# A change to a kernel

A Trainium2 kernel in Tile for eight cores. Each change is traced through the code before it is run; then its result is given, and at the end why.

## The inputs

From the reference program:

~~~python
D_MODEL = 2048
BATCH = 1
SEQ = 512
DEPTH = 1
HEAD_DIM = 128
N_HEADS = D_MODEL // HEAD_DIM
N_FOX_HEADS = N_HEADS // 2
N_NSA_HEADS = N_HEADS - N_FOX_HEADS
NSA_GROUP = 4
NSA_KV_HEADS = N_NSA_HEADS // NSA_GROUP
D_MIX = (N_FOX_HEADS + N_NSA_HEADS) * HEAD_DIM
CMP_BLOCK = 32
CMP_STRIDE = 16
SLC_BLOCK = 64
SLC_TOPK = 16
WINDOW = 512
Q_BLOCK = 128
D_FF = -(-8 * D_MODEL // (3 * 256)) * 256
RMS_EPS = 1e-6
NEG_INF = -1e30
FORCE_SCORE = 1e9
FOX_W = N_FOX_HEADS * HEAD_DIM
NSA_W = N_NSA_HEADS * HEAD_DIM
KV_W = NSA_KV_HEADS * HEAD_DIM
IN_SPLITS = (FOX_W, FOX_W, FOX_W, N_FOX_HEADS, NSA_W, KV_W, KV_W, KV_W, KV_W, KV_W, KV_W, 3 * N_NSA_HEADS)
IN_WIDTH = sum(IN_SPLITS)
kernel_name = "hybrid_fox_nsa_parallel_heads"
_drawn_inputs = setup_float32
def setup_float32(seed: int = 0) -> dict:
    key = jax.random.key(0)
    ks = jax.random.split(key, 20)
    f32 = jnp.float32
    nrm = lambda k, shape, s: jax.random.normal(k, shape, f32) * s
    gain = lambda k, shape: 1.0 + 0.02 * jax.random.normal(k, shape, f32)
    L = DEPTH
    return {
        "x": nrm(ks[0], (BATCH, SEQ, D_MODEL), 1.0),
        "attn_norm": gain(ks[1], (L, D_MODEL)),
        "w_in": nrm(ks[2], (L, D_MODEL, IN_WIDTH), D_MODEL ** -0.5),
        "fox_forget_bias": 3.0 + 0.5 * jax.random.normal(ks[3], (L, N_FOX_HEADS), f32),
        "fox_q_norm": gain(ks[4], (L, HEAD_DIM)),
        "fox_k_norm": gain(ks[5], (L, HEAD_DIM)),
        "nsa_q_norm": gain(ks[6], (L, HEAD_DIM)),
        "cmp_k_norm": gain(ks[7], (L, HEAD_DIM)),
        "slc_k_norm": gain(ks[8], (L, HEAD_DIM)),
        "win_k_norm": gain(ks[9], (L, HEAD_DIM)),
        "cmp_pos_k": nrm(ks[10], (L, CMP_BLOCK, HEAD_DIM), 0.02),
        "cmp_pos_v": nrm(ks[11], (L, CMP_BLOCK, HEAD_DIM), 0.02),
        "cmp_w_k": nrm(ks[12], (L, CMP_BLOCK, HEAD_DIM, HEAD_DIM), (CMP_BLOCK * HEAD_DIM) ** -0.5),
        "cmp_w_v": nrm(ks[13], (L, CMP_BLOCK, HEAD_DIM, HEAD_DIM), (CMP_BLOCK * HEAD_DIM) ** -0.5),
        "w_out": nrm(ks[14], (L, D_MIX, D_MODEL), D_MIX ** -0.5),
        "ffn_norm": gain(ks[15], (L, D_MODEL)),
        "w_gate": nrm(ks[16], (L, D_MODEL, D_FF), D_MODEL ** -0.5),
        "w_up": nrm(ks[17], (L, D_MODEL, D_FF), D_MODEL ** -0.5),
        "w_down": nrm(ks[18], (L, D_FF, D_MODEL), D_FF ** -0.5),
    }
def setup_float32(seed=0):
    import zlib
    import numpy as np
    out = dict(_drawn_inputs(seed))
    spreads = {}
    factors = {'attn_norm': 4.775,
     'fox_q_norm': 8.0,
     'fox_k_norm': 8.0,
     'nsa_q_norm': 8.0,
     'cmp_k_norm': 8.0,
     'slc_k_norm': 8.0,
     'win_k_norm': 8.0,
     'cmp_pos_k': 31.684,
     'cmp_pos_v': 25.34,
     'ffn_norm': 3.953}
    for name, (base, spread) in spreads.items():
        noise = np.random.default_rng([zlib.crc32(name.encode()), seed]).standard_normal(out[name].shape)
        drawn = base * np.exp(spread * noise) if base else spread * noise
        out[name] = __import__('jax').numpy.asarray(drawn.astype(out[name].dtype))
    for name, factor in factors.items():
        out[name] = (out[name] * factor).astype(out[name].dtype)
    return out
def setup_inputs():
    return {k: jnp.asarray(v).astype(jnp.bfloat16) for k, v in setup_float32(0).items()}
~~~

## The kernel

This version passes the check below. Parts that the changes do not touch are left out, as marked.

~~~python
import numpy as np
import concourse.bass as bass
from concourse import mybir
BF = mybir.dt.bfloat16
F32 = mybir.dt.float32
F16 = mybir.dt.float16
I32 = mybir.dt.int32
ACT = mybir.ActivationFunctionType
ALU = mybir.AluOpType
AX = mybir.AxisListType
G8 = [list(range(8))]
NEG = -1e30
EPS = 1e-6
SC = 128.0 ** -0.5
NT = 4
# ... lines 16 to 27 left out
def kernel(tc, ins, outs):
# ... lines 29 to 43 left out
    with (
        tc.sbuf_pool(name="cst", bufs=1) as cst,
        tc.sbuf_pool(name="wts", bufs=1) as wts,
        tc.sbuf_pool(name="act", bufs=1) as actp,
        tc.sbuf_pool(name="wk", bufs=2) as wk,
        tc.psum_pool(name="ps_mm", bufs=3) as ps_mm,
        tc.psum_pool(name="ps_s", bufs=2) as ps_s,
        tc.psum_pool(name="ps_t", bufs=2) as ps_t,
        tc.psum_pool(name="ps_o", bufs=1) as ps_o,
    ):
        nc.scalar.preload_act_table_set("natural_log_exp_and_others")
        ld = nc.sync.dma_start
        vec = cst.tile([128, 128], BF, name="vec")
        vec2 = cst.tile([128, 128], BF, name="vec2")
        xb = [actp.tile([128, 2048], BF, name=f"xb{t}", tag=f"xb{t}") for t in range(NT)]
        win = {n: wts.tile([128, 16, c], BF, name="win_" + n, tag="win_" + n) for n, c in
               (("kv", 128), ("kh", 68), ("qn", 128), ("kf", 128), ("qf", 128), ("vf", 128))}
        wout = wts.tile([128, 16, 256], BF, name="wout")
        wg = [wts.tile([128, 4, 704], BF, name=f"wg{i}") for i in range(4)]
        wx = wts.tile([128, 16, 128], BF, name="wx")
        wc = wts.tile([128, 2, 4, 128], BF, name="wc")
        xown = actp.tile([128, NT, 256], BF, name="xown")
        tab = cst.tile([128, 8], F32, name="tab")
        slope = tab[:, 0:1]
        fbias = cst.tile([128, 1], BF, name="fbias")
        nc.vector.memset(vec[:], 0.0)
        nc.vector.memset(vec2[:], 0.0)
        ld(out=vec[0:16, :], in_=ins["attn_norm"][0].rearrange("(k p) -> k p", p=128))
        def wpiece(name, c0, off, n, k0=0, k1=16):
            with nc.allow_non_contiguous_dma(reason="narrow gate columns"):
                return ld(out=win[name][:, k0:k1, c0:c0 + n], in_=w_in[:, k0:k1, bass.ds(off, n)])
        lds = []
        def load_x(t):
            lds.append(ld(out=xb[t][:], in_=x_d[t * 128:(t + 1) * 128, :]))
        for t in range(NT):
            load_x(t)
        for k0 in (0, 8):
            lds.append(wpiece("kv", 0, pid * 128 + (pid + 2) // 8 * 256 + 4104, 128, k0, k0 + 8))
        ld(out=tab[:], in_=tab_d[bass.ds(pid, 1), :].partition_broadcast(128))
        for i, n in enumerate(["fox_q_norm", "fox_k_norm", "nsa_q_norm", "cmp_k_norm", "slc_k_norm", "win_k_norm"]):
            ld(out=vec2[16 + i:17 + i, :], in_=ins[n][0:1, :])
        ld(out=vec2[22:24, :], in_=ins["ffn_norm"][0].rearrange("(k p) -> k p", p=128)[bass.ds(pid * 2, 2), :])
        ld(out=vec2[32:36, :], in_=ins["cmp_pos_k"][0])
        ld(out=vec2[36:40, :], in_=ins["cmp_pos_v"][0])
        lds.append(wpiece("kh", 0, pid * 64 + pid // 4 * 256 + 4872, 64))
        wpiece("kh", 64, pid + 3072, 1)
        wpiece("kh", 65, pid * 3 + 5640, 3)
        ld(out=fbias[:], in_=ins["fox_forget_bias"][0:1, bass.ds(pid, 1)].partition_broadcast(128))
        for k0 in (0, 8):
            lds.append(wpiece("qn", 0, pid * 128 + 3080, 128, k0, k0 + 8))
# ... lines 94 to 99 stand in the diff
        lds.append(ld(out=wout[:, 0:8], in_=ins["w_out"][0].rearrange("(k p) c -> p k c", p=128)[:, 0:8]))
        lds.append(ld(out=wout[:, 8:16], in_=ins["w_out"][0].rearrange("(k p) c -> p k c", p=128)[:, 8:16]))
        lds.append(ld(out=xown[:], in_=x_d.rearrange("(t p) c -> p t c", p=128)[:, :, bass.ds(pid * 256, 256)]))
# ... lines 103 to 115 stand in the diff
                wdn.append(actp.tile([128, 2048], BF, name=f"wdn{k}", tag=WD[k]))
            else:
                wdn.append(wts.tile([128, 2048], BF, name=f"wdn{k}", tag="win_" + WD[k]))
            lds.append(ld(out=wdn[k][0:n_, :], in_=ins["w_down"][0][k * 128:k * 128 + n_, :]))
        def chain_loads():
            for a, b in zip(lds[3:], lds):
                tc.add_manual_dep(a.ins, b.ins.name, mybir.DependencyInfo(mybir.DependencyClass.Sync, mybir.DependencyReason.DATA),
                                  reason="few loads in flight")
        ones = cst.tile([128, 128], F32, name="ones")
        nc.vector.memset(ones[:], 1.0)
        zero = cst.tile([128, 128], F32, name="zero")
        nc.vector.memset(zero[:], 0.0)
        identf = cst.tile([128, 128], F32, name="identf")
        nc.gpsimd.affine_select(out=identf[:], in_=ones[:], compare_op=ALU.is_equal, fill=0.0, base=0,
                                pattern=[[-1, 128]], channel_multiplier=1)
        ident = cst.tile([128, 128], BF, name="ident")
        nc.vector.tensor_copy(ident[:], identf[:])
        ident16 = cst.tile([128, 128], F16, name="ident16")
        nc.vector.tensor_copy(ident16[:], identf[:])
        epst = cst.tile([128, 1], F32, name="epst")
        nc.vector.memset(epst[:], EPS)
        ones_bf = cst.tile([128, 128], BF, name="ones_bf")
        nc.vector.memset(ones_bf[:], 1.0)
# ... lines 139 to 142 left out
        def exchange(dst, src, repeat=None, rearrange=None):
            with tc.collective(replica_groups=G8, shared_outs=[dst], sems=1) as cc:
                (recv,) = cc.sems
                inc = cc.remote_dma_broadcast_einops(dst, src, remote_sem=recv, repeat=repeat, rearrange=rearrange)
                cc.wait_inc(recv, inc, acquire=[dst])
        def rstd(dst, ms_in, scale):
            p, n = dst.shape[0], dst.shape[-1]
            tmp = wk.tile([128, 32], F32, name="rs_tmp")
            nc.scalar.activation(tmp[0:p, 0:n], ms_in, ACT.Ln, bias=epst[0:p], scale=scale)
            nc.scalar.activation(dst, tmp[0:p, 0:n], ACT.Exp, scale=-0.5)
        gT = cst.tile([128, 128], F32, name="gT")
        def gains(v, c0, c1):
            gps = ps_t.tile([128, 1024], BF, name="tp")
            nc.tensor.transpose(gps[:, 0:128], v[:], ident[:])
            nc.vector.tensor_copy(gT[:, c0:c1], gps[:, c0:c1])
        xT = [actp.tile([128, 16, 128], F16, name=f"xT{t}", tag=f"xT{t}") for t in range(NT)]
        hxs = {}
        def stats(t):
            hxs[t] = wk.tile([128, 2048], F16, name="hx", tag="hx")
            ssx = wk.tile([128, 2], F32, name="ssx")
            nc.scalar.activation(hxs[t][:], xb[t][:], ACT.Square, accum_out=ssx[:, 0:1])
# ... lines 164 to 166 left out
        def scale(t, rx):
            nc.vector.tensor_scalar(out=hxs[t][:], in0=xb[t][:], scalar1=rx[:], scalar2=None, op0=ALU.mult)
        def xpose(t, i):
            tp = ps_t.tile([128, 1024], F16, name="tp")
# ... lines 171 to 174 left out
        def xevac(t, i, tp, act=False):
# ... lines 176 to 178 left out
            else:
                nc.vector.tensor_tensor(out=xT[t][:, i * 8:i * 8 + 8, :], in0=tp[:].rearrange("p (a b) -> p a b", a=8),
                                        in1=gT[:, i * 8:i * 8 + 8].unsqueeze(2).to_broadcast([128, 8, 128]), op=ALU.mult)
        hT = {n: actp.tile([128, 512], F16, name=n + "T") for n in ("qf", "kf", "qn", "ks", "kw")}
        vf = actp.tile([128, NT, 128], F16, name="vf")
        vnsa = actp.tile([128, NT, 2, 128], F16, name="vnsa")
        kvp = actp.tile([128, 512], F16, name="kvp")
        kvall = actp.tile([128, 8, 512], F16, name="kvall")
        khp = actp.tile([128, NT, 64], F16, name="khp")
        khall = actp.tile([128, 8, NT, 64], F16, name="khall", tag="khall")
        fb = actp.tile([128, 512], F32, name="fb")
        z = actp.tile([128, NT, 4], F32, name="z")
        gates = actp.tile([128, NT, 3], F32, name="gates")
        kcT = actp.tile([128, 32], F16, name="kcT")
        vcT = actp.tile([128, 128], F16, name="vcT")
        nc.vector.memset(vcT[:], 0.0)
        vc = actp.tile([128, 128], F16, name="vc")
        pc = actp.tile([128, NT, 128], F16, name="pc")
        nc.vector.memset(pc[:], 0.0)
        oT = [actp.tile([128, 2, 128], F16, name=f"oT{t}") for t in range(NT)]
        x1 = [actp.tile([128, 256], F32, name=f"x1_{t}") for t in range(NT)]
        pay = [actp.tile([128, 258], BF, name=f"pay{t}") for t in range(NT)]
        fin = [actp.tile([128, 256], BF, name=f"fin{t}") for t in range(NT)]
        oall, x1all = {}, {}
        ut = cst.tile([128, 128], F32, name="ut")
        nc.gpsimd.affine_select(out=ut[:], in_=ones[:], compare_op=ALU.is_ge, fill=0.0, base=0,
                                pattern=[[1, 128]], channel_multiplier=-1)
        trib = cst.tile([128, 128], BF, name="trib")
        nc.gpsimd.affine_select(out=trib[:], in_=zero[:], compare_op=ALU.is_ge, fill=NEG, base=0,
                                pattern=[[-1, 128]], channel_multiplier=1)
        kpos = cst.tile([128, 512], F32, name="kpos")
        nc.gpsimd.iota(kpos[:], pattern=[[1, 512]], base=0, channel_multiplier=0, allow_small_or_imprecise_dtypes=True)
        abias = cst.tile([128, 512], F32, name="abias")
        cb0 = cst.tile([128, 32], F32, name="cb0")
        cbias = cst.tile([128, NT, 32], F32, name="cbias")
        gqk = cst.tile([128, 3], F32, name="gqk")
        gkv = cst.tile([128, 3], F32, name="gkv")
        def late_consts():
            gains(vec2, 16, 40)
            nc.vector.tensor_copy(gqk[:], gT[:, 16:19])
            nc.vector.tensor_scalar(out=gqk[:, 0:1], in0=gT[:, 16:17], scalar1=SC, scalar2=None, op0=ALU.mult)
            nc.vector.tensor_scalar(out=gqk[:, 2:3], in0=gT[:, 18:19], scalar1=SC, scalar2=None, op0=ALU.mult)
            nc.vector.scalar_tensor_tensor(out=gkv[:, 0:1], in0=gT[:, 20:21], scalar=tab[:, 1:2], in1=tab[:, 3:4], op0=ALU.mult, op1=ALU.add)
            nc.vector.scalar_tensor_tensor(out=gkv[:, 1:2], in0=gT[:, 21:22], scalar=tab[:, 2:3], in1=gkv[:, 0:1], op0=ALU.mult, op1=ALU.add)
        def bias_consts():
            nc.vector.tensor_scalar(out=abias[:], in0=kpos[:], scalar1=slope, scalar2=None, op0=ALU.mult)
            nc.gpsimd.affine_select(out=abias[:, 384:512], in_=abias[:, 384:512], compare_op=ALU.is_ge, fill=NEG, base=0,
                                    pattern=[[-1, 128]], channel_multiplier=1)
            nc.vector.tensor_scalar(out=cb0[:], in0=kpos[:, 0:32], scalar1=slope, scalar2=16.0, op0=ALU.mult, op1=ALU.mult)
# ... lines 228 to 251 stand in the diff
            nc.vector.tensor_copy(kh[:], ps[0:68, :])
            tp = ps_s.tile([128, 512], F32, name="s")
            for t in range(NT):
                nc.tensor.transpose(tp[:, t * 68:(t + 1) * 68], kh[:, t * 128:(t + 1) * 128], identf[0:68, 0:68])
            tv = tp[:, 0:272].rearrange("p (t c) -> p t c", t=NT)
# ... lines 257 to 269 stand in the diff
            nc.scalar.activation(y[:, 1, :], y[:, 0, :], ACT.Abs)
            nc.scalar.activation(y[:, 2, :], y[:, 1, :], ACT.Exp, scale=-1.0)
            nc.scalar.activation(y[:, 3, :], y[:, 2, :], ACT.Ln, bias=onec[:])
            lf = wk.tile([128, NT], F32, name="lf")
            nc.vector.scalar_tensor_tensor(out=lf[:], in0=y[:, 0, :], scalar=0.0, in1=y[:, 3, :], op0=ALU.min, op1=ALU.subtract)
            cps = ps_s.tile([128, 512], F32, name="s")
            for t in range(NT):
                lfb = wk.tile([128, 128], F32, name="lfb")
                nc.vector.tensor_scalar(out=lfb[:], in0=ones[:], scalar1=lf[:, t:t + 1], scalar2=-1.0, op0=ALU.mult, op1=ALU.mult)
                nc.tensor.matmul(cps[:, t * 128:(t + 1) * 128], lhsT=lfb[:], rhs=ut[:], start=True, stop=True)
            nc.vector.tensor_copy(fb[:, 0:128], cps[:, 0:128])
            for t in range(1, NT):
                nc.vector.tensor_scalar(out=fb[:, t * 128:(t + 1) * 128], in0=cps[:, t * 128:(t + 1) * 128],
                                        scalar1=fb[:, t * 128 - 1:t * 128], scalar2=None, op0=ALU.add)
            ge = wk.tile([128, NT, 3], F32, name="ge")
            nc.scalar.activation(ge[:], z[:, :, 1:4], ACT.Exp, scale=-1.0)
            nc.vector.tensor_scalar(out=ge[:], in0=ge[:], scalar1=1.0, scalar2=None, op0=ALU.add)
            nc.vector.reciprocal(gates[:], ge[:])
        def kv_prep():
            kv = kvall[:].rearrange("p (j g) f -> p j g f", g=2)
            nc.vector.tensor_copy(hT["ks"][:], kv[:, 2, bass.ds(grp_v, 1), :].rearrange("p o f -> p (o f)"))
            nc.scalar.copy(hT["kw"][:], kv[:, 3, bass.ds(grp_a, 1), :].rearrange("p o f -> p (o f)"))
        def v_prep():
            kh = khall[:].rearrange("p (i g h) t d -> p i g h t d", i=2, g=2)
            for i in range(2):
                nc.vector.tensor_copy(vnsa[:, :, i, :].rearrange("p t (h d) -> p h t d", h=2),
                                      kh[:, i, bass.ds(grp_v, 1)].rearrange("p o h t d -> p (o h) t d"))
        def compress():
            sel = actp.tile([128, 2, 4, 2, 31], F16, name="sel")
            kflat = kvall[:].rearrange("p r f -> p (r f)")
            cps = ps_o.tile([128, 512], F32, name="o")
            cpay = actp.tile([128, 2, 62], F32, name="cpay")
            for j in range(2):
                for g in range(2):
                    nc.vector.tensor_tensor(out=sel[:, j, :, g, :].rearrange("p i n -> p n i"), in0=kflat[:, bass.ds(pid_v * 4 + 512 * (2 * j + g), 496)].rearrange("p (n s) -> p n s", s=16)[:, :, 0:4],
                                            in1=gT[:, 32 + 4 * j:36 + 4 * j].unsqueeze(1).to_broadcast([128, 31, 4]), op=ALU.add)
# ... lines 306 to 312 left out
        def compress_send(cpay):
            exchange(call[:], cpay[:], repeat="R p j n -> S p R j n")
        def compress_norm():
            raw = wk.tile([128, 2, 31], F32, name="craw", bufs=1)
            cv = call[:].rearrange("p r j (g n) -> p j g n r", g=2)
            for j in range(2):
                nc.vector.reduce_sum(raw[:, j, :], cv[:, j, bass.ds(grp_v, 1), :, :].rearrange("p o n r -> p (o n) r"), axis=AX.X)
            sq = wk.tile([128, 31], F32, name="csq", bufs=1)
            nc.vector.tensor_tensor(out=sq[:], in0=raw[:, 0, :], in1=raw[:, 0, :], op=ALU.mult)
            mp = ps_o.tile([128, 512], F32, name="o")
            nc.tensor.matmul(mp[:, 0:31], lhsT=ones[:], rhs=sq[:], start=True, stop=True)
            cr = wk.tile([128, 31], F32, name="crs", bufs=1)
            rstd(cr[:], mp[:, 0:31], 1.0 / 128)
            nc.vector.scalar_tensor_tensor(out=kcT[:, 0:31], in0=raw[:, 0, :], scalar=gT[:, 19:20], in1=cr[:], op0=ALU.mult, op1=ALU.mult)
            nc.vector.tensor_copy(vcT[:, 0:31], raw[:, 1, :])
            tp = ps_t.tile([128, 1024], F16, name="tp")
            nc.tensor.transpose(tp[:, 0:128], vcT[:], ident16[:])
            nc.scalar.copy(vc[:], tp[:, 0:128])
        pTs = {}
        um = {}
        def unit_s(b, t):
            L = 128 * (t + 1)
            qn, kn = {"f": ("qf", "kf"), "s": ("qn", "ks"), "w": ("qn", "kw")}[b]
            S = ps_s.tile([128, 512], F32, name="s")
            nc.tensor.matmul(S[:, 0:L], lhsT=hT[qn][:, t * 128:(t + 1) * 128], rhs=hT[kn][:, 0:L], start=True, stop=(b != "f"))
            if b == "f":
                nc.tensor.matmul(S[:, L - 128:L], lhsT=ident[:], rhs=trib[:], start=False, stop=True)
            bias = fb[:, 0:L] if b == "f" else abias[:, 512 - L:512]
            tb = wk.tile([128, 512], F32, name="sm_t", tag="f32s", bufs=3)
            nm = wk.tile([128, 4], F32, name="sm_n", bufs=4)
            nc.vector.tensor_tensor_reduce(out=tb[:, 0:L], in0=S[:, 0:L], in1=bias, scale=-1.0, scalar=3e38,
                                           op0=ALU.add, op1=ALU.min, accum_out=nm[:, 0:1])
            pe = wk.tile([128, 512], F16, name="sm_p", tag="sm_p", bufs=3)
            nc.scalar.activation(pe[:, 0:L], tb[:, 0:L], ACT.Exp, bias=nm[:, 0:1], scale=-1.0, accum_out=nm[:, 1:2])
            um[b, t] = (nm, pe)
        def unit_p(b, t):
            L = 128 * (t + 1)
            nm, pe = um.pop((b, t))
            nc.vector.reciprocal(nm[:, 2:3], nm[:, 1:2])
            p = wk.tile([128, 512], F16, name="p_hat", tag="p_hat", bufs=3)
            if b == "f":
                nc.vector.tensor_scalar(out=p[:, 0:L], in0=pe[:, 0:L], scalar1=nm[:, 2:3], scalar2=None, op0=ALU.mult)
            else:
                gi = 1 if b == "s" else 2
                nc.vector.tensor_scalar(out=p[:, 0:L], in0=pe[:, 0:L], scalar1=nm[:, 2:3], scalar2=gates[:, t, gi:gi + 1],
                                        op0=ALU.mult, op1=ALU.mult)
            um[b, t] = p
        def unit_t(b, t):
            transposed(um.pop((b, t)), t + 1, (b, t), 0 if b == "s" else 1)
        def transposed(p, nb, key, eng):
            tp = ps_t.tile([128, 1024], F16, name="tp")
            for j in range(nb):
                nc.tensor.transpose(tp[:, j * 128:(j + 1) * 128], p[:, j * 128:(j + 1) * 128], ident16[:])
            pT = actp.tile([128, nb * 128], F16, name="pT_%s_%d" % key)
            if eng == 0:
                nc.vector.tensor_copy(pT[:], tp[:, 0:nb * 128])
# ... lines 369 to 406 stand in the diff
            wp = ps_s.tile([128, 512], F32, name="s")
            n = 0
            for b in range(2):
                for rr in range(8):
                    nc.tensor.matmul(wp[:, 0:256], lhsT=oall[t][:, rr, b, :], rhs=wout[:, b * 8 + rr, :], start=(n == 0), stop=(n == 15))
                    n += 1
            nc.vector.tensor_tensor(out=x1[t][:], in0=wp[:, 0:256], in1=xown[:, t, :], op=ALU.add)
            sq = wk.tile([128, 256], BF, name="sq1")
            st = wk.tile([128, 1], F32, name="st1")
            nc.scalar.activation(sq[:], x1[t][:], ACT.Square, accum_out=st[:])
            nc.vector.tensor_copy(pay[t][:, 256:258].bitcast(F32), st[:])
            xbs[t] = wk.tile([128, 256], BF, name="x1b")
            nc.vector.tensor_copy(xbs[t][:], x1[t][:])
        xbs = {}
        def stage_Wt(t):
            xb = xbs[t]
            tp = ps_t.tile([128, 1024], BF, name="tp")
            for i in range(2):
                nc.tensor.transpose(tp[:, i * 128:(i + 1) * 128], xb[:, i * 128:(i + 1) * 128], ident[:])
            nc.vector.tensor_tensor(out=pay[t][:, 0:256].rearrange("p (a b) -> p a b", a=2),
                                    in0=tp[:, 0:256].rearrange("p (a b) -> p a b", a=2),
                                    in1=gT[:, 22:24].unsqueeze(2).to_broadcast([128, 2, 128]), op=ALU.mult)
            x1all[t] = actp.tile([128, 8, 258], BF, name=f"x1all{t}", tag=f"xb{t}")
            exchange(x1all[t][:].bitcast(I32), pay[t][:].bitcast(I32), repeat="R p f -> S p R f")
        r2s = {}
        def pre(t):
            ms = wk.tile([128, 2], F32, name="ms1")
            st = wk.tile([128, 8], F32, name="st8")
            nc.gpsimd.tensor_copy(st[:], x1all[t][:, :, 256:258].bitcast(F32).rearrange("p r o -> p (r o)"))
            for h in (4, 2, 1):
                nc.gpsimd.tensor_tensor(out=st[:, 0:h], in0=st[:, 0:h], in1=st[:, h:2 * h], op=ALU.add)
            nc.gpsimd.tensor_scalar(out=ms[:, 0:1], in0=st[:, 0:1], scalar1=1.0 / 2048, scalar2=EPS, op0=ALU.mult, op1=ALU.add)
            nc.gpsimd.tensor_tensor(out=ms[:, 1:2], in0=ms[:, 0:1], in1=mhalf[:], op=ALU.pow)
            rb = wk.tile([128, 128], F32, name="rb")
            nc.vector.tensor_scalar(out=rb[:], in0=ones[:], scalar1=ms[:, 1:2], scalar2=None, op0=ALU.mult)
            r2s[t] = rb
        def stage_GU(t, mid=None):
            def mts(ps, w, nm):
                for m in range(nm):
                    for k in range(16):
                        nc.tensor.matmul(ps[:, m * 128:(m + 1) * 128], lhsT=w(k)[:, m * 128:(m + 1) * 128],
                                         rhs=x1all[t][:, k // 2, (k % 2) * 128:(k % 2 + 1) * 128], start=(k == 0), stop=(k == 15))
            hh = wk.tile([128, 6, 128], BF, name="hh")
            pg = mm_tile()
            mts(pg, lambda k: wg[k // 4][:, k % 4, 0:512], 4)
            rp = ps_s.tile([128, 512], F32, name="s")
            nc.tensor.matmul(rp[:, 0:128], lhsT=r2s[t][:], rhs=identf[:], start=True, stop=True)
            r2 = wk.tile([128, 128], F32, name="r2")
            nc.vector.tensor_copy(r2[:], rp[:, 0:128])
            pu = mm_tile()
            mts(pu, lambda k: wu[k // 4][:, k % 4, 0:512], 4)
            px = mm_tile()
            mts(px[:, 0:128], lambda k: wg[k // 4][:, k % 4, 512:640], 1)
            mts(px[:, 128:256], lambda k: wu[k // 4][:, k % 4, 512:640], 1)
            mts(px[:, 256:384], lambda k: wx[:, k, :], 1)
            gs = wk.tile([128, 4, 128], BF, name="gs", tag="sm_p", bufs=3)
            r2b = r2[:].unsqueeze(1).to_broadcast([128, 4, 128])
            nc.vector.tensor_tensor(out=gs[:], in0=pg[:].rearrange("p (a b) -> p a b", a=4), in1=r2b, op=ALU.mult)
            sg = wk.tile([128, 4, 128], BF, name="sg", tag="p_hat", bufs=3)
            nc.scalar.activation(sg[:], gs[:], ACT.Silu)
            us = wk.tile([128, 4, 128], BF, name="us")
            nc.vector.tensor_tensor(out=us[:], in0=pu[:].rearrange("p (a b) -> p a b", a=4), in1=r2b, op=ALU.mult)
            nc.vector.tensor_tensor(out=hh[:, 0:4, :], in0=us[:], in1=sg[:], op=ALU.mult)
            if mid:
                mid()
            xs = wk.tile([128, 3, 128], BF, name="xs")
            nc.vector.tensor_tensor(out=xs[:], in0=px[:, 0:384].rearrange("p (a b) -> p a b", a=3),
                                    in1=r2[:].unsqueeze(1).to_broadcast([128, 3, 128]), op=ALU.mult)
            sx = wk.tile([128, 2, 128], BF, name="sx")
            nc.scalar.activation(sx[:, 0, :], xs[:, 0, :], ACT.Silu)
            nc.scalar.activation(sx[0:64, 1, :], xs[0:64, 2, :], ACT.Silu)
            nc.vector.tensor_tensor(out=hh[:, 4, :], in0=xs[:, 1, :], in1=sx[:, 0, :], op=ALU.mult)
            u5 = wk.tile([64, 128], BF, name="u5")
            nc.vector.tensor_copy(u5[:], xs[64:128, 2, :])
            nc.vector.tensor_tensor(out=hh[0:64, 5, :], in0=u5[:], in1=sx[0:64, 1, :], op=ALU.mult)
            return hh
        def stage_D(t, hh):
            dpay = wk.tile([128, 8, 256], BF, name="dpay", tag="hx")
            drcv = wk.tile([128, 8, 256], BF, name="drcv", tag="oall", bufs=2)
            for c in range(4):
# ... lines 487 to 490 left out
                dst = dpay[:, 2 * c:2 * c + 2, :].rearrange("p a b -> p (a b)")
                if c % 2 == 0:
                    nc.scalar.copy(dst, dp[:])
                else:
                    nc.vector.tensor_copy(dst, dp[:])
            exchange(drcv[:], dpay[:], rearrange="R p S f -> S p R f")
            drs[t] = drcv
        def stage_F(t):
            drcv = drs[t]
            if t == NT - 1:
                rp = ps_o.tile([128, 512], F32, name="o")
                for rr in range(8):
                    nc.tensor.matmul(rp[:, 0:256], lhsT=ident[:], rhs=drcv[:, rr, :], start=(rr == 0), stop=(rr == 7))
                nc.vector.tensor_tensor(out=fin[t][:], in0=rp[:, 0:256], in1=x1[t][:], op=ALU.add)
            else:
                rs = wk.tile([128, 256], F32, name="dsum")
                nc.vector.reduce_sum(rs[:], drcv[:].rearrange("p r f -> p f r"), axis=AX.X)
                nc.vector.tensor_tensor(out=fin[t][:], in0=rs[:], in1=x1[t][:], op=ALU.add)
            oout = actp.tile([128, 8, 256], BF, name="oout", tag=("khall", "kvall")[t % 2])
            exchange(oout[:], fin[t][:], repeat="R p f -> S p R f")
            ld(out=out[t * 128:(t + 1) * 128, :], in_=oout[:].rearrange("p r f -> p (r f)"))
        E = mybir.EngineType
        with tc.manual_schedule(engines={E.PE, E.Activation, E.DVE, E.Pool}):
            gains(vec, 0, 16)
            rx = stats(0)
            scale(0, rx)
            tps = {}
            for t in range(NT):
                for i in range(2):
                    tps[t, i] = xpose(t, i)
# ... lines 521 to 623 stand in the diff
            stage_D(1, hs[1])
            hs[3] = stage_GU(3, mid=lambda: stage_F(1))
            stage_D(2, hs[2])
            stage_D(3, hs[3])
            stage_F(2)
            stage_F(3)
~~~

## The check

Each version is built for the chip and then run in the instruction-level simulator with its race detector on. The run must end, and the outputs must be finite and agree with the reference within bounds. A version can fail by a data race, a semaphore race, a deadlock, NaN or inf, wrong values, a read of memory that it has not written, or a refusal by the build. The simulator fills memory that was never written with NaN and refuses most reads of bytes that still belong to an earlier tile. Tile gives a tile its slot at its first write; tiles of one tag take their slots in the order in which the code first writes them, while other ready work may be reordered; a deadlock over slots is found when the kernel is built.

## Change 1, to the kernel above

~~~diff
--- before.py
+++ after.py
@@ -94,6 +94,8 @@
         for n, off in (("kf", 1024), ("qf", 0), ("vf", 2048)):
             for k0 in (0, 8):
                 lds.append(wpiece(n, 0, pid * 128 + off, 128, k0, k0 + 8))
+                if n == "qf" and k0 == 8:
+                    gated = lds[-1]
             if n == "kf":
                 for j, nn in enumerate(("cmp_w_k", "cmp_w_v")):
                     lds.append(ld(out=wc[:, j], in_=ins[nn][0].rearrange("l d e -> d l e")))
@@ -103,13 +105,15 @@
         wg_d = ins["w_gate"][0].rearrange("(k p) c -> p k c", p=128)
         wu_d = ins["w_up"][0].rearrange("(k p) c -> p k c", p=128)
         for i in range(4):
-            lds.append(ld(out=wg[i][:], in_=wg_d[:, i * 4:i * 4 + 4, :]))
+            for j in (0, 2):
+                lds.append(ld(out=wg[i][:, j:j + 2], in_=wg_d[:, i * 4 + j:i * 4 + j + 2, :]))
         wu, wdn = [], []
         WU = ("kv", "qn", "kf", "qf")
         WD = ("xT0", "xT1", "xT2", "xT3", "vf", "kh")
         def load_wu(i):
             wu.append(wts.tile([128, 4, 704], BF, name=f"wu{i}", tag="win_" + WU[i]))
-            lds.append(ld(out=wu[i][:], in_=wu_d[:, i * 4:i * 4 + 4, :]))
+            for j in (0, 2):
+                lds.append(ld(out=wu[i][:, j:j + 2], in_=wu_d[:, i * 4 + j:i * 4 + j + 2, :]))
         def load_wd(k):
             n_ = 128 if k < 5 else 64
             if k < 4:
@@ -228,24 +232,29 @@
             for t in range(NT):
                 nc.gpsimd.affine_select(out=cbias[:, t, :], in_=cb0[:], compare_op=ALU.is_ge, fill=NEG, base=128 * t - 31,
                                         pattern=[[-16, 32]], channel_multiplier=1)
-        def piece_t(ps, name, t, c=128):
+        def piece_t(ps, name, t, c=128, at=None):
+            at = t if at is None else at
             for k in range(16):
-                nc.tensor.matmul(ps[0:c, t * 128:(t + 1) * 128], lhsT=win[name][:, k, :], rhs=xT[t][:, k, :], start=(k == 0), stop=(k == 15))
+                nc.tensor.matmul(ps[0:c, at * 128:(at + 1) * 128], lhsT=win[name][:, k, :], rhs=xT[t][:, k, :], start=(k == 0), stop=(k == 15))
         def mm_tile():
             return ps_mm.tile([128, 512], F32, name="mm")
         def sq_of(ps):
-            sq = wk.tile([128, 512], BF, name="sq")
-            nc.scalar.activation(sq[:], ps[:], ACT.Square)
+            sq = wk.tile([128, 256], BF, name="sq")
+            nc.scalar.activation(sq[:], ps[:, 0:256], ACT.Square)
             return sq
         def normed(dst, ps, sq, gain, pw):
             sp = ps_s.tile([128, 512], F32, name="s")
-            nc.tensor.matmul(sp[:], lhsT=ones_bf[:], rhs=sq[:], start=True, stop=True)
-            cf = wk.tile([128, 512], F32, name="cf", tag="f32s", bufs=3)
-            nc.scalar.activation(cf[:], sp[:], ACT.Ln, bias=epst[:], scale=1.0 / 128)
+            nc.tensor.matmul(sp[:, 0:256], lhsT=ones_bf[:], rhs=sq[:], start=True, stop=True)
+            cf = wk.tile([128, 256], F32, name="cf")
+            nc.scalar.activation(cf[:], sp[:, 0:256], ACT.Ln, bias=epst[:], scale=1.0 / 128)
             nc.scalar.activation(cf[:], cf[:], ACT.Exp, scale=pw)
-            nc.vector.scalar_tensor_tensor(out=dst, in0=ps[:], scalar=gain, in1=cf[:], op0=ALU.mult, op1=ALU.mult)
-        def send_kv(ps, sq):
-            normed(kvp[:], ps, sq, gkv[:, 1:2], tab[:, 4:5])
+            return nc.vector.scalar_tensor_tensor(out=dst, in0=ps[:, 0:256], scalar=gain, in1=cf[:], op0=ALU.mult, op1=ALU.mult)
+        def send_kv_a(psA, sqA):
+            normed(kvp[:, 0:256], psA, sqA, gkv[:, 1:2], tab[:, 4:5])
+        def send_kv_b(psB, sqB):
+            last = normed(kvp[:, 256:512], psB, sqB, gkv[:, 1:2], tab[:, 4:5])
+            tc.add_manual_dep(gated.ins, last.ins.name, mybir.DependencyInfo(mybir.DependencyClass.Sync, mybir.DependencyReason.DATA),
+                              reason="the key exchange goes first")
             exchange(kvall[:], kvp[:], repeat="R p f -> S p R f")
         def proj_kh(ps):
             kh = wk.tile([68, 512], F32, name="kh", tag="f32s", bufs=3)
@@ -257,13 +266,15 @@
             nc.vector.tensor_copy(khp[:], tv[:, :, 0:64])
             nc.vector.tensor_copy(z[:], tv[:, :, 64:68])
             exchange(khall[:], khp[:], repeat="R p t d -> S p R t d")
-        def v_fox(ps):
-            vT = wk.tile([128, 512], F16, name="vT", bufs=1)
-            nc.scalar.copy(vT[:], ps[:])
+        def v_copy(ps):
+            vT = wk.tile([128, 256], F16, name="vT")
+            nc.scalar.copy(vT[:], ps[:, 0:256])
+            return vT
+        def v_fox(h, vT):
             tp = ps_t.tile([128, 1024], F16, name="tp")
-            for t in range(NT):
+            for t in range(2):
                 nc.tensor.transpose(tp[:, t * 128:(t + 1) * 128], vT[:, t * 128:(t + 1) * 128], ident16[:])
-            nc.vector.tensor_copy(vf[:].rearrange("p t d -> p (t d)"), tp[:, 0:512])
+            nc.vector.tensor_copy(vf[:, 2 * h:2 * h + 2, :].rearrange("p t d -> p (t d)"), tp[:, 0:256])
         def fox_gate():
             y = wk.tile([128, 4, NT], F32, name="zy")
             nc.vector.tensor_tensor(out=y[:, 0, :], in0=z[:, :, 0], in1=fbias[:].to_broadcast([128, NT]), op=ALU.add)
@@ -369,38 +380,39 @@
             else:
                 nc.scalar.copy(pT[:], tp[:, 0:nb * 128])
             pTs[key] = pT
-        def attend_cmp():
+        def attend_cmp(h):
+            t0 = 2 * h
             S = ps_s.tile([128, 512], F32, name="s")
-            for t in range(NT):
-                nc.tensor.matmul(S[:, t * 32:t * 32 + 31], lhsT=hT["qn"][:, t * 128:(t + 1) * 128], rhs=kcT[:, 0:31], start=True, stop=True)
-            sb = wk.tile([128, NT, 31], F32, name="c_s", bufs=1)
-            nc.vector.tensor_tensor(out=sb[:], in0=S[:, 0:128].rearrange("p (t n) -> p t n", t=NT)[:, :, 0:31], in1=cbias[:, :, 0:31], op=ALU.add)
-            mx = wk.tile([128, 4, NT], F32, name="c_m", bufs=1)
+            for t in range(2):
+                nc.tensor.matmul(S[:, t * 32:t * 32 + 31], lhsT=hT["qn"][:, (t0 + t) * 128:(t0 + t + 1) * 128], rhs=kcT[:, 0:31], start=True, stop=True)
+            sb = wk.tile([128, 2, 31], F32, name="c_s")
+            nc.vector.tensor_tensor(out=sb[:], in0=S[:, 0:64].rearrange("p (t n) -> p t n", t=2)[:, :, 0:31], in1=cbias[:, t0:t0 + 2, 0:31], op=ALU.add)
+            mx = wk.tile([128, 4, 2], F32, name="c_m")
             nc.vector.reduce_max(mx[:, 0, :], sb[:], axis=AX.X)
             nc.vector.tensor_scalar(out=mx[:, 1, :], in0=mx[:, 0, :], scalar1=-1e29, scalar2=None, op0=ALU.max)
-            nc.vector.tensor_tensor(out=sb[:], in0=sb[:], in1=mx[:, 1, :].unsqueeze(2).to_broadcast([128, NT, 31]), op=ALU.subtract)
+            nc.vector.tensor_tensor(out=sb[:], in0=sb[:], in1=mx[:, 1, :].unsqueeze(2).to_broadcast([128, 2, 31]), op=ALU.subtract)
             nc.scalar.activation(sb[:], sb[:], ACT.Exp)
+            return sb, mx
+        def cmp_probs(h, sb, mx):
+            t0 = 2 * h
             nc.vector.reduce_sum(mx[:, 2, :], sb[:], axis=AX.X)
             nc.vector.tensor_scalar(out=mx[:, 2, :], in0=mx[:, 2, :], scalar1=1e-30, scalar2=None, op0=ALU.max)
             nc.vector.reciprocal(mx[:, 3, :], mx[:, 2, :])
-            nc.vector.tensor_tensor(out=mx[:, 3, :], in0=mx[:, 3, :], in1=gates[:, :, 0], op=ALU.mult)
-            nc.vector.tensor_tensor(out=pc[:, :, 0:31], in0=sb[:], in1=mx[:, 3, :].unsqueeze(2).to_broadcast([128, NT, 31]), op=ALU.mult)
-        def cmp_xpose():
-            transposed(pc[:].rearrange("p t n -> p (t n)"), NT, ("c", 0), 1)
-        def pv_nsa(t):
+            nc.vector.tensor_tensor(out=mx[:, 3, :], in0=mx[:, 3, :], in1=gates[:, t0:t0 + 2, 0], op=ALU.mult)
+            nc.vector.tensor_tensor(out=pc[:, t0:t0 + 2, 0:31], in0=sb[:], in1=mx[:, 3, :].unsqueeze(2).to_broadcast([128, 2, 31]), op=ALU.mult)
+        def cmp_xpose(h):
+            transposed(pc[:, 2 * h:2 * h + 2, :].rearrange("p t n -> p (t n)"), 2, ("c", h), 1)
+        def pv(t):
             o = ps_o.tile([128, 512], F32, name="o")
+            for j in range(t + 1):
+                nc.tensor.matmul(o[:, 0:128], lhsT=vf[:, j, :], rhs=pTs["f", t][:, j * 128:(j + 1) * 128], start=(j == 0), stop=(j == t))
             first = True
             for i, b in enumerate("sw"):
                 for j in range(t + 1):
-                    nc.tensor.matmul(o[:, 0:128], lhsT=vnsa[:, j, i, :], rhs=pTs[b, t][:, j * 128:(j + 1) * 128], start=first, stop=False)
+                    nc.tensor.matmul(o[:, 128:256], lhsT=vnsa[:, j, i, :], rhs=pTs[b, t][:, j * 128:(j + 1) * 128], start=first, stop=False)
                     first = False
-            nc.tensor.matmul(o[:, 0:128], lhsT=vc[:], rhs=pTs["c", 0][:, t * 128:(t + 1) * 128], start=False, stop=True)
-            nc.scalar.copy(oT[t][:, 1, :], o[:, 0:128])
-        def pv_fox(t):
-            o = ps_o.tile([128, 512], F32, name="o")
-            for j in range(t + 1):
-                nc.tensor.matmul(o[:, 0:128], lhsT=vf[:, j, :], rhs=pTs["f", t][:, j * 128:(j + 1) * 128], start=(j == 0), stop=(j == t))
-            nc.scalar.copy(oT[t][:, 0, :], o[:, 0:128])
+            nc.tensor.matmul(o[:, 128:256], lhsT=vc[:], rhs=pTs["c", t // 2][:, (t % 2) * 128:(t % 2 + 1) * 128], start=False, stop=True)
+            nc.scalar.copy(oT[t][:].rearrange("p b f -> p (b f)"), o[:, 0:256])
             oall[t] = wk.tile([128, 8, 2, 128], F16, name="oall", tag="oall", bufs=2)
             exchange(oall[t][:], oT[t][:], repeat="R p b f -> S p R b f")
         def stage_W(t):
@@ -521,103 +533,110 @@
                     if t == 2 and i == 1:
                         late_consts()
                         bias_consts()
-                        pkv, pkh = mm_tile(), mm_tile()
-                        piece_t(pkv, "kv", 0)
-                        piece_t(pkv, "kv", 1)
+                        pa, pb, pkh = mm_tile(), mm_tile(), mm_tile()
+                        piece_t(pa, "kv", 0)
+                        piece_t(pa, "kv", 1)
                     if i == 0 and t + 1 < NT:
                         rx = stats(t + 1)
                     xevac(t, i, tps[t, i], act=(t >= 2 and i == 1))
                     if i == 0 and t + 1 < NT:
                         scale(t + 1, rx)
-            piece_t(pkv, "kv", 2)
-            piece_t(pkv, "kv", 3)
-            sq = sq_of(pkv)
+            sqa = sq_of(pa)
+            piece_t(pb, "kv", 2, at=0)
+            send_kv_a(pa, sqa)
+            piece_t(pb, "kv", 3, at=1)
+            sqb = sq_of(pb)
             piece_t(pkh, "kh", 0, 68)
-            send_kv(pkv, sq)
+            send_kv_b(pb, sqb)
             for t in range(1, NT):
                 piece_t(pkh, "kh", t, 68)
-            pq = mm_tile()
-            piece_t(pq, "qn", 0)
-            proj_kh(pkh)
-            for t in range(1, NT):
-                piece_t(pq, "qn", t)
-            sq = sq_of(pq)
             load_wu(0)
-            ps = {n: None for n in ("kf", "qf", "vf")}
-            fillers = [(n, t) for n in ("kf", "qf", "vf") for t in range(NT)]
-            hooks = {}
-            def fill(k=1):
-                for _ in range(k):
-                    if not fillers:
-                        return
+            GAIN = {"qn": gqk[:, 2:3], "kf": gqk[:, 1:2], "qf": gqk[:, 0:1]}
+            fillers = [(n, t) for h in range(2) for n in ("qn", "kf", "qf", "vf") for t in (2 * h, 2 * h + 1)]
+            pend, cur = [], {}
+            def later(n, h, ps):
+                if n == "vf":
+                    vT = v_copy(ps)
+                    pend.append(lambda: v_fox(h, vT))
+                else:
+                    sq = sq_of(ps)
+                    pend.append(lambda: normed(hT[n][:, h * 256:h * 256 + 256], ps, sq, GAIN[n], -0.5))
+            def fill():
+                n = None
+                if fillers:
                     n, t = fillers.pop(0)
-                    if t == 0:
-                        ps[n] = mm_tile()
-                    piece_t(ps[n], n, t)
-                    if (n, t) in (("qf", 0), ("vf", 0)):
-                        m = {"qf": "kf", "vf": "qf"}[n]
-                        normed(hT[m][:], ps[m], hooks[m], gqk[:, 1:2] if m == "kf" else gqk[:, 0:1], -0.5)
-                    if t == 3 and n != "vf":
-                        hooks[n] = sq_of(ps[n])
-                        load_wu(2 if n == "kf" else 3)
-                    if (n, t) == ("vf", 3):
-                        v_fox(ps["vf"])
+                    if t % 2 == 0:
+                        cur[n] = mm_tile()
+                    piece_t(cur[n], n, t, at=t % 2)
+                todo = pend[:]
+                del pend[:]
+                for f in todo:
+                    f()
+                if n and t % 2 == 1:
+                    later(n, t // 2, cur.pop(n))
+                    if n == "vf" and t == 3:
                         for k in range(6):
                             load_wd(k)
                         chain_loads()
-            fill(1)
-            load_wu(1)
-            normed(hT["qn"][:], pq, sq, gqk[:, 2:3], -0.5)
-            fill(1)
+                    elif t == 3:
+                        load_wu({"qn": 1, "kf": 2, "qf": 3}[n])
+            fill()
+            proj_kh(pkh)
+            fill()
+            fill()
             fox_gate()
+            fill()
             kv_prep()
             cpay = compress()
             compress_send(cpay)
-            units = [(b, t) for t in range(NT) for b in "sw"] + [("f", t) for t in range(NT)]
+            units = [(b, t) for h in range(2) for bs in ("sw", "f") for t in (2 * h, 2 * h + 1) for b in bs]
             nu = len(units)
-            for i in range(nu + 2):
+            cs = {}
+            for i in range(15):
                 if i < nu:
                     unit_s(*units[i])
                 if i == 1:
                     v_prep()
                 if 1 <= i <= nu:
                     unit_p(*units[i - 1])
-                if i >= 2:
+                if 2 <= i < nu + 2:
                     unit_t(*units[i - 2])
                 fill()
+                if i == 4:
+                    compress_norm()
                 if i == 5:
-                    compress_norm()
+                    cs[0] = attend_cmp(0)
+                if i == 6:
+                    cmp_probs(0, *cs[0])
                 if i == 7:
-                    attend_cmp()
+                    cmp_xpose(0)
+                    pv(0)
                 if i == 9:
-                    cmp_xpose()
+                    pv(1)
+                    cs[1] = attend_cmp(1)
                 if i == 10:
-                    pv_nsa(0)
+                    cmp_probs(1, *cs[1])
                 if i == 11:
-                    pv_fox(0)
-                    pv_nsa(1)
+                    cmp_xpose(1)
+                    stage_W(0)
                 if i == 12:
-                    pv_fox(1)
-                    pv_nsa(2)
+                    stage_Wt(0)
+                    pre(0)
+                    pv(2)
+                    stage_W(1)
                 if i == 13:
-                    pv_fox(2)
-                    pv_nsa(3)
-            pv_fox(3)
-            stage_W(0)
-            stage_W(1)
-            stage_Wt(0)
-            pre(0)
-            stage_W(2)
-            stage_Wt(1)
-            pre(1)
+                    stage_Wt(1)
+                    pre(1)
+                    pv(3)
             for i in range(4):
                 nc.vector.tensor_copy(wx[:, i * 4:i * 4 + 4, 0:64], wg[i][:, :, 640:704])
                 nc.vector.tensor_copy(wx[:, i * 4:i * 4 + 4, 64:128], wu[i][:, :, 640:704])
             hs, drs = {}, {}
+            hs[0] = stage_GU(0)
+            stage_W(2)
+            stage_W(3)
             stage_Wt(2)
             pre(2)
-            hs[0] = stage_GU(0)
-            stage_W(3)
             hs[1] = stage_GU(1, mid=lambda: (stage_Wt(3), pre(3)))
             stage_D(0, hs[0])
             hs[2] = stage_GU(2, mid=lambda: stage_F(0))
~~~

### Trace

1. The diff, hunk by hunk.
- Loads: `gated` names the second half of the `qf` load. The `wg` and `wu` loads are split into halves of two k-blocks.
- `piece_t` gains `at`. `sq_of` and `normed` work on 256 columns, and `cf` gets its own tag. `send_kv` becomes `send_kv_a` and `send_kv_b`, with a manual dependency.
- `v_fox` is halved and `v_copy` is new.
- `attend_cmp`, `cmp_probs` and `cmp_xpose` work by half h. `pv` merges two functions and uses columns 0:128 and 128:256 of the one `o` bank.
- Schedule: `pa, pb, pkh` take the three `mm` slots. There is a new `fillers` list, a new `pend` list, a new `units` order and a fixed loop of 15 trips. `stage_W`, `stage_Wt` and `pre` move.

2. Load gate. In `chain_loads` the first argument is the later load and the second names what it waits for. So `tc.add_manual_dep(gated.ins, last.ins.name, ...)` makes the `qf` half wait for the second `kvp` write. Could that write need a load queued behind the gate? It needs `xb`, `win_kv`, `tab`, `vec` and `vec2`. `kh` and `qn` are also issued before `kf` and `qf`. Everything needed stands ahead of the gate, so no cycle appears here.

3. Split weight loads. For i=3, j=2, `wg_d[:, 14:16]` goes to `wg[3][:, 2:4]`. All four blocks of each tile are covered, and `wu` is the same. `lds` gets longer, and the chain still pairs a later load with an earlier one.

4. Key path. `pa` receives tiles 0 and 1 at columns 0:128 and 128:256. `pb` receives tiles 2 and 3 through `at=0` and `at=1`. `sq_of` reads 0:256, which is written in both. `kvp[:, 0:256]` and `kvp[:, 256:512]` are both written before `exchange(kvall[:], kvp[:], ...)`. This closes.

5. `mm` slots (bufs=3), in order of first write: pa, pkv-b, pkh, qn0, kf0, qf0, vf0, qn1, kf1, qf1, vf1 (the digit is the half). Does each newcomer find its predecessor's last reader already traced?
- qn0 replaces pa, read last in `send_kv_a`.
- kf0 replaces pb, read last in `send_kv_b`.
- qf0 replaces pkh, read in `proj_kh`.
- vf0 (fill 7) replaces qn0, normed at fill 3.
- qn1 (fill 9) replaces kf0, normed at fill 5.
- kf1 (fill 11) replaces qf0, normed at fill 7.
- qf1 (fill 13) replaces vf0, copied at fill 8.
- vf1 (fill 15) replaces qn1, normed at fill 11.

No slot cycle results.

6. Are the projections ready when the attention units read them? The fillers pop in the order qn t0, qn t1, kf t0, kf t1, qf t0, qf t1, vf t0, vf t1, qn t2, qn t3, kf t2, kf t3, qf t2, qf t3, vf t2, vf t3. Four fills stand before the loop: one before `proj_kh(pkh)`, two after it, one after `fox_gate()`. Trip i then makes fill number i+5, after its `unit_s`, `unit_p` and `unit_t`. A tile's odd t only queues `normed` in `pend` through `later`. `todo = pend[:]` runs it at the next fill, because `later` is called after the `todo` loop.

7. First trips.
- Fill 2 is qn t1. Fill 3 norms `hT["qn"][:, 0:256]`.
- Trip 0 calls `unit_s("s", 0)`, which reads qn columns 0:128. Those are written.
- Fill 4 is kf t1, normed at fill 5 (trip 0). Fill 6 is qf t1, normed at fill 7 (trip 2).
- Trip 4 calls `unit_s("f", 0)`, which reads `qf` and `kf` columns 0:128. Both are written, and the first half holds.

8. Middle trip. `units` is s0, w0, s1, w1, f0, f1, s2, w2, s3, w3, f2, f3.
- Trip 4 makes fill 9 (qn t2). Trip 5 makes fill 10 (qn t3), which ends by queuing the `normed` for `hT["qn"][:, 256:512]`.
- Trip 6 begins with `unit_s("s", 2)`. Its matmul has `lhsT=hT[qn][:, t * 128:(t + 1) * 128]` with t=2, so it reads qn columns 256:384.
- The only writer of those columns is the queued `normed`, which runs in fill 11, at the end of trip 6.

Could the scheduler put the write first? The code runs under `tc.manual_schedule` over PE, Activation, DVE and Pool, and Tile derives dependencies from traced order. The write is traced after the read, so it becomes a write after a read and must follow. `hT["qn"]` has its own tile in `actp` with bufs=1, so no earlier value for these columns exists. The matmul reads bytes never written.

9. Last trips. Fill 14 (trip 9) is qf t3 and its `normed` runs in fill 15 (trip 10). `unit_s("f", 2)` at the top of trip 10 reads `qf` columns 256:384 first. This is a second fault of the same kind. The `kf` second half is normed at fill 13 (trip 8), in time.

10. Remaining places.
- `attend_cmp(1)` at trip 9 comes after the qn write.
- `v_fox(1, ...)` runs in the fill of trip 12, before `pv(2)` there.
- In `pv`, the `f` group has finished before the second group's start clears the bank's written bits. The Trainium skill's PSUM page says the clear touches bits and not data, so columns 0:128 survive.
- The `oall` slots (bufs=2): `stage_W(0)` reads at trip 11 before `pv(2)` at trip 12, and `stage_W(1)` reads before `pv(3)`. These close.
- `x1b`: `stage_W(2)` comes after `stage_Wt(0)`, and `stage_W(3)` after `stage_Wt(1)`. These close.

11. Weighing. The read of qn columns 256:384 in trip 6 is certain on every schedule that respects the traced order, and it is met before the `qf` one. No deadlock or refusal was found ahead of it. The forecast is a failure by a read of never-written memory. The fill is NaN, so the same fault could instead be reported as NaN in the scores.

Verdict before the run: it reads memory that it has not written, or goes out of bounds (chance of passing: 4 in 100).

### Result

The version read memory that it had not written, or went out of bounds.

~~~text
concourse.bass_interp.WorkerFailure: Worker process crashed during simulation: 1 (exit code 1), 2 (exit code 1), 3 (exit code 1), 4 (exit code 1), 5 (exit code 1), 6 (exit code 1), 7 (exit code 1), 8 (exit code 1)
Worker 1 raised RuntimeError: Attempt to read data for sbuf tensor qnT_216 (id: 44) accessed memory that's uninitialized
(The other workers' errors are in this exception's `raised`, and on stderr.)
~~~

## Trying a fix

Step 8 found it: worker 1's `qnT_216` (id: 44) is `hT["qn"]`, whose columns 256:384 `unit_s("s", 2)` reads before the queued `normed`. Step 9 gives the same slip for `qf`. Moving `fill()` ahead of `unit_s` in every trip supplies both writes in time.

~~~diff
--- before.py
+++ after.py
@@ -594,4 +594,5 @@
             cs = {}
             for i in range(15):
+                fill()
                 if i < nu:
                     unit_s(*units[i])
@@ -602,5 +603,4 @@
                 if 2 <= i < nu + 2:
                     unit_t(*units[i - 2])
-                fill()
                 if i == 4:
                     compress_norm()
~~~

Fill 11 now writes `qn` 256:512 before `unit_s("s", 2)`, and fill 15 writes `qf` 256:512 before `unit_s("f", 2)`. Fills keep their numbers, so `mm`, `sq` and `cf` slots turn over in the same order, and no tile or exchange is added. `v_fox(1, vT)` still precedes `pv(2)`. The remaining risk is a fault in the later stages that the crash hid, such as a race or a slot order; none shows in the printed lines. Chance of passing: 85 in 100.

The patched version passed the check.

The run confirms that the read of unwritten bytes is gone and that no later stage failed in the check; the patched version was not run on a chip. The patch cures the fault and keeps the halves. In traced order, every unit now stands behind one more projection piece. Draining `pend` alone before `unit_s` would also put both writes first.

## Why change 1 failed

The deciding rule comes from the code and from the stated check: a read traced before the only write of its bytes gets no earlier writer.

`unit_s` is unchanged from the passing kernel. There `normed(hT["qn"][:], pq, sq, gqk[:, 2:3], -0.5)` filled all 512 columns before the loop.

A chip would be harmed too (not run): the matmul would multiply leftover SBUF bytes into the scores, and the later write could not repair them.

The trace in hindsight. Step 8 decided it, on the fill arithmetic of steps 6 and 7. A recount of fills, units and `mm` slots gives the same numbers. The message settles the doubt in step 11: the fault is reported as uninitialized memory, not as NaN. Step 9's second fault was real by the code, though the failing run does not show it. The patched version lacks it, since fill 15 now opens trip 10, ahead of `("f", 2)`. No step leaned on left-out lines for the finding.

To carry over. When a whole-tile producer is split into halves and deferred through a queue of closures, number the drain calls against the consumer loop and check, for the first consumer of every half, that the drain which writes it is traced before the read.
